# A change to a kernel

A Trainium2 kernel in Tile. Each change is traced through the code before it is run; then its result is given, and at the end why.

## The inputs

From the reference program:

~~~python
D_MODEL = 1024
BATCH = 1
SEQ = 2048
DEPTH = 1
PLE_DIM = 256
D_MIX = D_MODEL
M_HEADS = 4
M_HEAD_DIM = D_MIX // 2 // M_HEADS
M_WIDTH = M_HEADS * M_HEAD_DIM
CHUNK = 64
CONV_WIDTH = 4
F_BIAS_LO = 3.0
F_BIAS_HI = 6.0
A_HEADS = 4
A_HEAD_DIM = (D_MIX - M_WIDTH) // A_HEADS
A_QK_DIM = A_HEAD_DIM // 2
A_WIDTH = A_HEADS * A_HEAD_DIM
ROPE_THETA = 500000.0
ROPE_DIM = A_QK_DIM // 4
Q_BLOCK = 128
D_FF = 4 * D_MODEL
EPS = 1e-6
SPLIT_SIZES = (M_WIDTH, M_WIDTH, M_WIDTH, M_WIDTH, M_HEADS, M_HEADS, A_WIDTH, A_WIDTH, A_WIDTH)
D_IN = 4 * M_WIDTH + 2 * M_HEADS + 3 * A_WIDTH
kernel_name = 'hybrid_mlstm_diffattn_block'
_first_inputs = setup_inputs
_narrow_inputs = setup_inputs
~~~

The reference program's inputs, by name, type and shape:

~~~text
x: float32 [1, 2048, 1024]
p: float32 [1, 1, 2048, 256]
attn_norm_g: float32 [1, 1024]
w_in: float32 [1, 1024, 3592]
conv_w: float32 [1, 4, 1024]
conv_b: float32 [1, 1024]
igate_b: float32 [1, 4]
fgate_b: float32 [1, 4]
mlstm_norm_g: float32 [1, 512]
q_norm_g: float32 [1, 64]
k_norm_g: float32 [1, 64]
lambda_q1: float32 [1, 64]
lambda_k1: float32 [1, 64]
lambda_q2: float32 [1, 64]
lambda_k2: float32 [1, 64]
attn_sub_norm_g: float32 [1, 512]
w_out: float32 [1, 1024, 1024]
mlp_norm_g: float32 [1, 1024]
w_up: float32 [1, 1024, 4096]
w_down: float32 [1, 4096, 1024]
ple_norm_g: float32 [1, 1024]
w_ple_gate: float32 [1, 1024, 1024]
w_ple_proj: float32 [1, 256, 1024]
~~~

## The kernel

This version passes the check below. Parts that the changes do not touch are left out, as marked.

~~~python
from contextlib import ExitStack
import concourse.bass as bass
import concourse.tile as tile
from concourse import mybir
from concourse._compat import with_exitstack
F32 = mybir.dt.float32
F32R = mybir.dt.float32r
BF16 = mybir.dt.bfloat16
AF = mybir.ActivationFunctionType
ALU = mybir.AluOpType
AX = mybir.AxisListType
PSUM = bass.MemoryType.PSUM
DRAM = bass.MemoryType.DRAM
P = 128
D = 1024
S = 2048
KT = D // P
NH = 4
FF = 4096
EPS = 1e-6
T1 = 512
NT1 = S // T1
T2 = 1024
NT2 = S // T2
LAM_INIT = 0.8 - 0.6
QSC = 128.0 ** -0.5
NW, NR, NKT, LEAD = 8, 2, 4, 4
PACE = 0.85
KSD = 1
NKS = 2
FY = 1.2
AHEAD = 1
MOVES = [(("z", "s"), ("z", "ta")), (), (("ta", "s"),), (("z", "s"),)]
ORDER = [("a", 0), ("a", 1), ("a", 2), ("m", 0), ("m", 1), ("a", 3), ("m", 2), ("m", 3)]
@with_exitstack
def hybrid_block(ctx: ExitStack, tc: tile.TileContext, a: dict, out: bass.AP):
    nc = tc.nc
    const = ctx.enter_context(tc.tile_pool(name="const", bufs=1))
    dram = ctx.enter_context(tc.tile_pool(name="dram", bufs=1, space=DRAM))
    shared = ctx.enter_context(tc.tile_pool(name="shared", bufs=1))
    banks = Banks(ctx.enter_context(tc.tile_pool(name="banks", bufs=1, space=PSUM)))
    yT = [dram.tile([D, T2], F32, name=f"yT_d{i}") for i in range(NT2)]
    hd = dram.tile([D, T1], F32, name="h_d")
    qkdr = dram.tile([NH, NT1, P, 4, T1], F32, name="qk_d")
    vdr = dram.tile([NH // 2, NT1, P, 4, 2 * P], F32, name="v_d")
    wbuf = shared.tile([P, 2 * NW * 528], F32R, name="wbuf")
    ubuf = shared.tile([P, 16 * T1], F32R, name="ubuf")
    ybuf = shared.tile([P, 3 * 1024], F32R, name="ybuf")
    pre = shared.tile([P, T1], F32, name="pre")
    acc0 = shared.tile([P, T1], F32, name="acc0")
    rbuf = shared.tile([P, max(4096, 3072 + NR * 528)], F32, name="rbuf")
    ident = const.tile([P, P], F32, name="ident")
    identr = const.tile([P, P], F32R, name="identr")
    identb = const.tile([P, P], BF16, name="identb")
    masks = const.tile([P, 2, P], BF16, name="masksb")
    ones = const.tile([P, P], F32, name="ones")
    nc.vector.memset(ones, 1.0)
    negh = const.tile([P, 1], F32, name="negh")
    g23 = const.tile([P, 3, KT], F32, name="g23")
    nc.vector.memset(negh, -0.5)
    warm = const.tile([P, 1], F32, name="warm")
    nc.scalar.activation(warm, negh, AF.Copy)
    def split(raw, hi, lo, eng=nc.gpsimd):
        nc.scalar.activation(hi, raw, AF.Copy)
        eng.tensor_tensor(out=lo, in0=raw, in1=hi.bitcast(F32), op=ALU.subtract)
    nb = T1 // P
    def rstd_col(sq, pc, v):
        for b in range(nb):
            nc.tensor.matmul(pc[:, b:b + 1], lhsT=sq[:, b * P:(b + 1) * P], rhs=ones[:, 0:1], start=True, stop=True)
        nc.vector.tensor_scalar(out=v, in0=pc[:, 0:nb], scalar1=1.0 / D, scalar2=EPS, op0=ALU.mult, op1=ALU.add)
        nc.gpsimd.tensor_tensor(out=v, in0=v, in1=negh.broadcast_to([P, nb]), op=ALU.pow)
    def spread(v, pb, out_t):
        for b in range(nb):
            nc.vector.tensor_scalar(out=out_t[:, b * P:(b + 1) * P], in0=ident, scalar1=v[:, b:b + 1], scalar2=None,
                                    op0=ALU.mult)
        nc.tensor.matmul(pb, lhsT=ones, rhs=out_t, start=True, stop=True)
        nc.vector.tensor_copy(out_t, pb)
    phase1(tc, a, wbuf, ubuf, rbuf, banks, yT, hd, qkdr, vdr, ident, identr, identb, masks, ones, negh, split, rstd_col, spread, acc0)
    phase2(tc, a, wbuf, ubuf, rbuf, ybuf, pre, acc0, g23, banks, yT, hd, out, split, rstd_col, spread)
def cut(buf, base, *dims, cast=None):
    n = 1
    for d in dims:
        n *= d
    t = buf[:, base:base + n]
    if cast:
        t = t.bitcast(cast)
    if len(dims) == 2:
        t = t.rearrange("p (a b) -> p a b", a=dims[0])
    elif len(dims) == 3:
        t = t.rearrange("p (a b c) -> p a b c", a=dims[0], b=dims[1])
    return t
class Ring:
    def __init__(self, pool):
        self.pool = pool
        self.sets = {}
    def put(self, tag, tiles):
        self.sets[tag] = [tiles, 0]
    def tile(self, shape, dtype, tag=None, name=None, bufs=1):
        tag = tag or name
        if tag not in self.sets:
            b = self.pool.tile([shape[0], bufs] + list(shape[1:]), dtype, name=f"{tag}_r")
            self.put(tag, [b[:, i] for i in range(bufs)])
        e = self.sets[tag]
        t = e[0][e[1] % len(e[0])]
        e[1] += 1
        return t
def mm3(nc, ps, pairs, start=True, stop=True):
    n = len(pairs)
    for i, (lh, ll, rh, rl) in enumerate(pairs):
        nc.tensor.matmul(ps, lhsT=lh, rhs=rh, start=(start and i == 0), stop=False)
        nc.tensor.matmul(ps, lhsT=lh, rhs=rl, start=False, stop=False)
        nc.tensor.matmul(ps, lhsT=ll, rhs=rh, start=False, stop=(stop and i == n - 1))
class Banks:
    def __init__(self, pool):
        self.b = [pool.tile([P, T1], F32, name=f"bank{i}") for i in range(8)]
    def deal(self, **n):
        self.rings, self.at = {}, {}
        i = 0
        for k, c in n.items():
            self.rings[k] = self.b[i:i + c]
            self.at[k] = 0
            i += c
        assert i <= 8
    def move(self, src, dst):
        r = self.rings[src]
        k = self.at[src] % len(r)
        b = r[k]
        self.rings[src] = r[k + 1:] + r[:k]
        self.at[src] = 0
        d = self.rings[dst]
        k = self.at[dst] % len(d)
        self.rings[dst] = d[k:] + [b] + d[:k]
        self.at[dst] = 0
    def tile(self, shape, dtype, tag):
        r = self.rings[tag]
        t = r[self.at[tag] % len(r)]
        self.at[tag] += 1
        return cut(t[0:shape[0]], 0, *shape[1:], cast=None if dtype == F32 else dtype)
def phase1(tc, a, wbuf, ubuf, rbuf, ps, yT, hd, qkdr, vdr, ident, identr, identb, masks, ones, negh, split, rstd_col, spread, acc0):
    nc = tc.nc
    with ExitStack() as ctx:
        pool = lambda name, bufs=1, **k: ctx.enter_context(tc.tile_pool(name=name, bufs=bufs, **k))
        pa = Ring(pool("p1a"))
        pu = Ring(pool("p1u"))
        st = Ring(pool("p1s"))
        pm = Ring(pool("p1m"))
        pc = pool("p1c")
        pw = Ring(None)
        half = NW * 528
        for tag, base in (("whi", 0), ("wlo", half)):
            pw.put(tag, [cut(wbuf, base + i * 528, 2, 264) for i in range(NW)])
        pu.put("xk", [cut(rbuf, i * 1024, KT, P) for i in range(2)])
        pu.put("sq", [cut(rbuf, 2048, KT, P)])
        pw.put("wraw", [cut(rbuf, 3072 + i * 528, 2, 264) for i in range(NR)])
        gcol = pc.tile([P, KT], F32, name="gcol")
        nc.sync.dma_start(gcol, a["attn_g"])
        cw = pc.tile([P, 8, 4], F32, name="cw")
        cb = pc.tile([P, 8], F32, name="cb")
        gb = pc.tile([P, 8], F32, name="gb")
        small = pc.tile([P, 16], F32, name="small")
        mg, sg, le, nlam, mrow = small[:, 0:4], small[:, 4:8], small[:, 8:10], small[:, 10:11], small[0:1, 11:15]
        qkg = pc.tile([P, 2, 64], F32, name="qkg")
        rope = pc.tile([P, 16, 2, 16], F32, name="rope")
        def constants():
            nc.sync.dma_start(ident, a["ident"])
            nc.vector.tensor_copy(identr, ident)
            nc.vector.tensor_copy(identb, ident)
            nc.vector.tensor_tensor(out=sel, in0=ident[:, 0:16], in1=ident[:, 32:48], op=ALU.add)
            nc.sync.dma_start(cw, a["conv_w"])
            nc.sync.dma_start(cb, a["conv_b"])
# ... lines 171 to 180 left out
            mtmp = pa.tile([P, 2 * P], F32, tag="vs", name="vs", bufs=2).rearrange("p (a b) -> p a b", a=2)
            nc.sync.dma_start(mtmp, a["masks"])
            nc.vector.tensor_copy(masks, mtmp)
            lv = pa.tile([P, 2 * P], F32, tag="vs", name="vs", bufs=2).rearrange("p (a b) -> p a b", a=4)
            nc.sync.dma_start(lv, a["lam"].broadcast_to([P, 4, 64]))
            nc.vector.tensor_tensor(out=lv[:, 0:4:2], in0=lv[:, 0:4:2], in1=lv[:, 1:4:2], op=ALU.mult)
            nc.vector.tensor_reduce(out=le, in_=lv[:, 0:4:2], op=ALU.add, axis=AX.X)
            nc.scalar.activation(le, le, AF.Exp)
            nc.vector.tensor_tensor(out=nlam, in0=le[:, 1:2], in1=le[:, 0:1], op=ALU.subtract)
            nc.vector.tensor_scalar(out=nlam, in0=nlam, scalar1=LAM_INIT, scalar2=None, op0=ALU.subtract)
        sel = pc.tile([P, 16], F32R, name="sel")
        tail = pc.tile([P, 8, 3], F32, name="tail")
        nc.vector.memset(tail, 0.0)
        nc.vector.memset(mrow, 0.0)
        C1 = [pc.tile([P, 129], F32, name=f"C1_{h}") for h in range(NH)]
        w_in = a["w_in"]
        Uh = cut(ubuf, 0, 4, KT, P)
        Ul = cut(ubuf, 4096, 4, KT, P)
        gB = gcol.unsqueeze(2).broadcast_to([P, KT, P])
        pl = lambda t: t.rearrange("p a b -> p (a b)")
        def load_w(g, width, first=False):
            r = []
            for k in range(0, KT, 2):
                raw = pw.tile([P, 2, 264], F32, tag="wraw")[:, :, :width]
                hi = pw.tile([P, 2, 264], F32R, tag="whi")
                lo = pw.tile([P, 2, 264], F32R, tag="wlo")
                nc.sync.dma_start(raw, w_in[g, :, k:k + 2, :width])
                hi, lo = hi[:, :, :width], lo[:, :, :width]
                if first and k % 4 == 0:
                    nc.vector.tensor_copy(hi, raw)
                    nc.vector.tensor_tensor(out=lo, in0=raw, in1=hi.bitcast(F32), op=ALU.subtract)
                else:
                    split(raw, hi, lo)
                r += [(hi[:, i], lo[:, i]) for i in range(2)]
            return r
        wseq, wq = [], []
        for kind, j in ORDER:
            if kind == "a":
                wseq += [(8, 264)] + [(8 + g, 256) for g in range(1, 6)]
            else:
                wseq += [(g, 256) for g in (0, 1, 2, 3, 4, 5, 7, 6)]
        def next_w():
            while wseq and len(wq) < 1 + AHEAD:
                wq.append(load_w(*wseq.pop(0)))
            return wq.pop(0)
        def u_front(j, tb):
            if rcol[j] is None:
                rcol[j] = pc.tile([P, 2, 4], F32, name=f"rcol{j}")
                stats.add(j)
            xk = pu.tile([P, KT, P], F32, tag="xk", name="xk")
            start = j == 0 and tb == 0 and j in stats
            if start:
                for k in range(KT):
                    if k % 4 == 0:
                        nc.sync.dma_start(xk[:, k:k + 4], a["x_in"][0, :, k:k + 4])
                    if k == 0:
                        wq.append(load_w(*wseq.pop(0), True))
                    nc.scalar.activation(Uh[:, 0, k], xk[:, k], AF.Copy, scale=gcol[:, k:k + 1])
                    nc.vector.scalar_tensor_tensor(out=Ul[:, 0, k], in0=xk[:, k], scalar=gcol[:, k:k + 1],
                                                   in1=Uh[:, 0, k].bitcast(F32), op0=ALU.mult, op1=ALU.subtract)
            else:
                nc.sync.dma_start(xk, a["x_in"][4 * j + tb])
            acc = None
            if j in stats:
                sq = pu.tile([P, KT, P], F32, tag="sq", name="sq", bufs=1)
                acc = pu.tile([P, P], F32, tag="acc", name="acc", bufs=2)
                nc.scalar.activation(pl(sq), pl(xk), AF.Square)
                n = KT // 2
                while n:
                    o = sq[:, 0:n] if n > 1 else acc.unsqueeze(1)
                    (nc.gpsimd if j > 0 else nc.vector).tensor_tensor(out=o, in0=sq[:, 0:n], in1=sq[:, n:2 * n], op=ALU.add)
                    n //= 2
            if not start:
                nc.vector.tensor_tensor(out=xk, in0=xk, in1=gB, op=ALU.mult)
            return None if start else xk, acc
        def u_back(j, tb, xk, acc):
            if xk is not None:
                split(xk, Uh[:, tb], Ul[:, tb], nc.gpsimd if j and tb % 2 else nc.vector)
            if acc is not None:
                r = rcol[j]
                c = r[:, 0, tb:tb + 1]
                pr = ps.tile([P, 1], F32, "m")
                nc.tensor.matmul(pr, lhsT=acc, rhs=ones[:, 0:1], start=True, stop=True)
                nc.vector.tensor_scalar(out=c, in0=pr, scalar1=1.0 / D, scalar2=EPS, op0=ALU.mult, op1=ALU.add)
                nc.gpsimd.tensor_tensor(out=c, in0=c, in1=negh, op=ALU.pow)
                nc.vector.tensor_scalar(out=r[:, 1, tb:tb + 1], in0=c, scalar1=0.5, scalar2=None, op0=ALU.mult)
        def make_u(j, fronts):
            for tb in range(4):
                u_back(j, tb, *(fronts.pop(0) if fronts else u_front(j, tb)))
            stats.discard(j)
        stats = set()
        rcol = [None] * NT1
        todo = []
        def step_m(n=1):
            while n and todo:
                try:
                    next(todo[0])
                    n -= 1
                except StopIteration:
                    todo.pop(0)
        def flush_m():
            while todo:
                step_m()
        def nat(W, tb, n, z):
            prs = [(Uh[:, tb, k], Ul[:, tb, k], W[k][0][:, :n], W[k][1][:, :n]) for k in range(KT)]
            for q in range(2):
                mm3(nc, z[:, :n], prs[4 * q:4 * q + 4], q == 0, q == 1)
                step_m(1)
                yield 1.4
        def trn(W, m, z):
            b = slice(m * P, (m + 1) * P)
            prs = [(W[k][0][:, b], W[k][1][:, b], Uh[:, :, k], Ul[:, :, k]) for k in range(KT)]
            for q in range(4):
                mm3(nc, z.rearrange("p (a b) -> p a b", a=4), prs[2 * q:2 * q + 2], q == 0, q == 3)
                step_m(1)
                yield 1.4
        cols = [[] for _ in range(NT1)]
        def z_attn(j, ahead):
            late = []
            for g in range(6):
                n = 264 if g == 0 else 256
                if g == 5:
                    ahead()
                W = next_w()
                if g == 0:
                    G = pm.tile([P, 2, NH, 4], F32, tag="G", name="G", bufs=1)
                for tb in range(4):
                    z = ps.tile([P, T1], F32, "z")
# ... lines 309 to 314 left out
                    if g % 3 == 0:
                        vs = pa.tile([P, 2 * P], F32, tag="vs", name="vs", bufs=2)
                        nc.scalar.activation(vs, z[:, 0:256], AF.Copy, scale=r)
                        nc.sync.dma_start(vdr[g // 3, j, :, tb], vs)
                    else:
                        h = 2 * (g // 3) + g % 3 - 1
                        KS = qk_prep(nc, pa, st, 4 * j + tb, z, r, qkg, rope, negh, j < KSD)
                        late.append((KS, qkdr[h, j, :, :, tb * P:(tb + 1) * P]))
                    if len(late) >= NKS or (late and g % 3 == 0):
                        k_out(nc, pa, ps, identr, *late.pop(0), j < KSD)
                if g == 0:
                    todo.append(gates(tc, nc, pm, ps, G, mrow, ident, ones, cols[j]))
            for x in late:
                k_out(nc, pa, ps, identr, *x, j < KSD)
        def z_mlstm(j, ahead):
            rrow = pu.tile([P, T1], F32, tag="row", name="row", bufs=1)
            spread(rcol[j][:, 0], ps.tile([P, T1], F32, "m"), rrow)
            for h in range(NH):
                V1 = pm.tile([P, 4, 129], F32, tag="V1", name="V1", bufs=2)
                og = pm.tile([P, 4, P], F32, tag="og", name="og", bufs=2)
                qk = []
                def vo():
                    W = next_w()
                    for tb in range(4):
                        z = ps.tile([P, T1], F32, "z")
                        yield from nat(W, tb, 256, z)
                        nc.scalar.activation(V1[:, tb, 0:128], z[:, 0:128], AF.Copy, scale=rcol[j][:, 0, tb:tb + 1])
                        nc.scalar.activation(og[:, tb], z[:, 128:256], AF.Tanh, scale=rcol[j][:, 1, tb:tb + 1])
                    nc.vector.memset(V1[:, :, 128:129], 1.0)
                def qkt():
                    W = next_w()
                    for m in range(2):
                        z = ps.tile([P, T1], F32, "z")
                        yield from trn(W, m, z)
                        blk = 4 * m + h
                        zc = pm.tile([P, 3 + T1], F32, tag="zc", name="zc", bufs=2)
# ... lines 351 to 353 left out
                        cv = pm.tile([P, T1], F32, tag="cv", name="cv", bufs=1)
# ... lines 355 to 360 left out
                        th = pm.tile([P, T1], F32, tag="qT" if m == 0 else "kT", name="qkT", bufs=1)
                        nc.scalar.activation(th, cv, AF.Tanh)
                        nc.vector.scalar_tensor_tensor(out=th, in0=th, scalar=1.0, in1=cv, op0=ALU.add, op1=ALU.mult)
                        qk.append(th)
                for part in ((vo, qkt) if h < NH - 1 else (qkt, vo)):
                    if h == NH - 1 and part is vo:
                        ahead()
                    yield from part()
                todo.append(mlstm(tc, nc, pm, ps, st, j, h, qk[0], qk[1], V1, og, cols[j], C1[h], mg[:, h:h + 1], sel,
                                  ident, identb, masks, negh, yT))
        units = [(j, h, tb) for j in range(NT1) for h in range(NH) for tb in range(4)]
        done = set()
        def attention():
            KK, VV, YO, Q, F, B = {}, {}, {}, {}, {}, {}
            n = len(units)
            def load_q(u):
                j, h, tb = units[u]
                qt = pa.tile([P, 2, 2, 2 * P], F32R, tag="QT", name="QT", bufs=2)
                for e in range(2):
                    for d in range(2):
                        nc.sync.dma_start(qt[d * 64:(d + 1) * 64, e].bitcast(F32),
                                          qkdr[h, j, e * 64:(e + 1) * 64, 0:2, tb * P:(tb + 2) * P])
                Q[u] = Q[u + 1] = qt
            for u in range(n + 2):
                fg, bg = iter(()), iter(())
                v = u
                if v < n:
                    j, h, tb = units[v]
                    while j not in done:
                        yield 0.0
                    if v % 2 == 0:
# ... lines 392 to 398 left out
                    if tb == 0:
                        KK[h] = []
                        for jj in range(j + 1):
                            kt = pa.tile([P, 2, T1], F32R, tag="KT", name="kt", bufs=NKT)
                            nc.sync.dma_start(kt.bitcast(F32), qkdr[h, jj, :, 2:4])
                            KK[h].append(kt)
                    F[v] = []
                    fg = attn_front(nc, pa, ps, st, 4 * j + tb, Q.pop(v)[:, :, :, (tb % 2) * P:(tb % 2 + 1) * P], KK[h],
                                    nlam, identb, masks, F[v])
                v = u - 1
                if 0 <= v < n:
                    j, h, tb = units[v]
                    if tb == 0:
                        VV[h] = []
                        for jj in range(j + 1):
                            vt = pa.tile([P, 4, P], F32, tag="V", name="vt", bufs=4)
                            nc.sync.dma_start(vt, vdr[h // 2, jj, :, :, (h % 2) * P:(h % 2 + 1) * P])
                            VV[h].append(vt)
                    B[v] = []
                    bg = attn_back(nc, pa, ps, st, 4 * j + tb, h, F.pop(v), VV[h], ident, negh, B[v])
                live = [fg, bg]
                first = True
                for _ in range(LEAD):
                    for x in fg:
                        yield x
                        break
                while live:
# ... lines 426 to 430 left out
                    if first:
                        first = False
                        v = u - 2
                        if 0 <= v < n:
                            j, h, tb = units[v]
                            if tb == 0:
                                YO[h] = pa.tile([P, T1], F32, tag="yo", name="yo", bufs=1)
                            py = ps.tile([P, P], F32, "ta")
                            nc.tensor.transpose(py, B.pop(v)[0], ident)
                            nc.scalar.activation(YO[h][:, tb * P:(tb + 1) * P], py, AF.Copy, scale=sg[:, h:h + 1])
                            if tb == 3:
                                nc.sync.dma_start(yT[j // 2][(4 + h) * P:(5 + h) * P, (j % 2) * T1:(j % 2 + 1) * T1], YO[h])
        def first_out():
# ... lines 444 to 448 left out
            def load(m):
                raw = pw.tile([P, KT, P], F32, tag="oraw")
                hi = pw.tile([P, KT, P], F32R, tag="ohi")
                lo = pw.tile([P, KT, P], F32R, tag="olo")
                nc.sync.dma_start(raw, a["w_out"][m])
                split(raw, hi, lo)
                return hi, lo
            Y = []
            for k in range(KT):
                raw = pu.tile([P, T1], F32, tag="yraw")
# ... lines 459 to 464 left out
            W = [load(0), load(1)]
            for m in range(KT):
                hi, lo = W.pop(0)
                hm = pu.tile([P, T1], F32, tag="hm")
                nc.sync.dma_start(hm, a["xT"][m * P:(m + 1) * P, 0:T1])
                z = ps.tile([P, T1], F32, "z")
# ... lines 471 to 475 left out
                sq = pu.tile([P, T1], F32, tag="yraw") if m else acc0
# ... lines 477 to 482 left out
        def project():
            fronts = []
            for i, (kind, j) in enumerate(ORDER):
                if i == 0 or j != ORDER[i - 1][1]:
                    make_u(j, fronts)
                def ahead():
                    if i + 1 < len(ORDER) and ORDER[i + 1][1] != j:
                        fronts.extend(u_front(ORDER[i + 1][1], tb) for tb in range(2))
                yield from (z_mlstm if kind == "m" else z_attn)(j, ahead)
                if kind == "a":
                    done.add(j)
            yield from first_out()
        ps.deal(s=1, ta=1, z=4, m=2)
# ... lines 496 to 498 left out
        while 0 not in done:
# ... lines 500 to 525 left out
def gates(tc, nc, pm, ps, G, mrow, ident, ones, cols):
    g = lambda shape, nm: pm.tile(shape, F32, tag="g_" + nm, name="g_" + nm, bufs=1)
# ... lines 528 to 536 left out
    pt = ps.tile([P, 2, P], F32, "m")
# ... lines 538 to 546 left out
    p2 = ps.tile([1, 2, NH, 4], F32, "m")
    nc.tensor.matmul(p2[:, 0], lhsT=ml[:, 127:128], rhs=ident[0:16, 0:16], start=True, stop=True)
    nc.tensor.matmul(p2[:, 1], lhsT=b[:, 127:128], rhs=ident[0:16, 0:16], start=True, stop=True)
    mb = g([1, 2, NH, 4], "mb")
    nc.vector.tensor_copy(mb, p2)
# ... lines 552 to 560 left out
    p3 = ps.tile([16, 2], F32, "m")
    nc.tensor.matmul(p3[:, 0:1], lhsT=mpc_row.rearrange("p a b -> p (a b)"), rhs=ones[0:1, 0:1], start=True, stop=True)
    mc = g([16, 1], "mc")
    nc.vector.tensor_copy(mc, p3[:, 0:1])
    nc.vector.tensor_scalar(out=ml, in0=ml, scalar1=mc, scalar2=None, op0=ALU.max)
    X = q[:, 3]
# ... lines 567 to 570 left out
    X2 = pm.tile([P, P], F32R, tag="g_X", name="g_X", bufs=3)
    nc.vector.tensor_scalar(out=X2, in0=ident, scalar1=0.0, scalar2=None, op0=ALU.mult)
    nc.vector.tensor_copy(X2[0:16], X)
    nc.vector.tensor_tensor(out=X2[32:48], in0=X, in1=X2[0:16].bitcast(F32), op=ALU.subtract)
# ... lines 575 to 578 left out
    dg = g([16, 16], "dg")
    nc.vector.tensor_scalar(out=dg, in0=ident[0:16, 0:16], scalar1=wt[:, 127:128], scalar2=None, op0=ALU.mult)
    nc.vector.tensor_scalar(out=wt, in0=wt, scalar1=QSC, scalar2=None, op0=ALU.mult)
    yield
    p4 = ps.tile([P, 5, 16], F32, "m")
    for i in range(4):
        nc.tensor.transpose(p4[:, i], q[:, i], ident[0:16, 0:16])
    nc.tensor.matmul(p4[:, 4], lhsT=ones[0:16], rhs=dg, start=True, stop=True)
    ct = pm.tile([P, 5, 16], F32, tag="g_ct", name="g_ct", bufs=3)
    nc.vector.tensor_copy(ct, p4)
    cols.extend((X2, ct))
    yield
def mlstm(tc, nc, pm, ps, st, j, h, qT, kT, V1, og, cols, C1, mg, sel, ident, identb, masks, negh, yT):
    X, ct = cols
    N1 = pm.tile([P, 4, 129], F32, tag="N1", name="N1", bufs=1)
    ss = st.tile([P, 4], F32, tag="mss", name="mss", bufs=4)
    for c in range(4):
        r = h * 4 + c
        sl = slice(c * P, (c + 1) * P)
        first = j == 0 and c == 0
        p1 = ps.tile([P, 3, P], F32, "m")
        nc.tensor.matmul(p1[:, 0], lhsT=sel[:, r:r + 1].broadcast_to([P, P]), rhs=X, start=True, stop=False)
        nc.tensor.matmul(p1[:, 0], lhsT=identb, rhs=masks[:, 1], start=False, stop=True)
        nc.tensor.matmul(p1[:, 1], lhsT=kT[:, sl], rhs=qT[:, sl], start=True, stop=True)
        nc.tensor.transpose(p1[:, 2], kT[:, sl], ident)
        Dm = pm.tile([P, P], F32, tag="Dm", name="Dm", bufs=2)
        nc.scalar.activation(Dm, p1[:, 0], AF.Exp, bias=ct[:, 0, r:r + 1])
        nc.vector.scalar_tensor_tensor(out=Dm, in0=p1[:, 1], scalar=QSC, in1=Dm, op0=ALU.mult, op1=ALU.mult)
        kw = pm.tile([P, P], F32, tag="kw", name="kw", bufs=2)
# ... lines 608 to 610 left out
        p2 = ps.tile([P, 3, 129], F32, "m")
        nc.tensor.matmul(p2[:, 0], lhsT=Dm, rhs=V1[:, c], start=True, stop=True)
        if not first:
            nc.tensor.matmul(p2[:, 1], lhsT=qT[:, sl], rhs=C1, start=True, stop=True)
        nc.tensor.matmul(p2[:, 2], lhsT=kw, rhs=V1[:, c], start=True, stop=True)
        if first:
            nc.vector.tensor_copy(N1[:, c], p2[:, 0])
            nc.vector.tensor_copy(C1, p2[:, 2])
        else:
            I1 = pm.tile([P, 129], F32, tag="I1", name="I1", bufs=1)
# ... lines 621 to 623 left out
        scr = pm.tile([P, P], BF16, tag="scr", name="scr", bufs=1)
        nc.scalar.activation(scr, N1[:, c, 0:128], AF.Square, accum_out=ss[:, c:c + 1])
        yield
    dd = st.tile([P, 4], F32, tag="mdd", name="mdd", bufs=4)
# ... lines 628 to 630 left out
    nc.vector.scalar_tensor_tensor(out=dd, in0=dd, scalar=EPS, in1=dd, op0=ALU.mult, op1=ALU.mult)
    nc.vector.scalar_tensor_tensor(out=ss, in0=ss, scalar=1.0 / P, in1=dd, op0=ALU.mult, op1=ALU.add)
    nc.gpsimd.tensor_tensor(out=ss, in0=ss, in1=negh.broadcast_to([P, 4]), op=ALU.pow)
    for c in range(4):
        nc.scalar.activation(N1[:, c, 0:128], N1[:, c, 0:128], AF.Copy, scale=ss[:, c:c + 1])
        nc.vector.scalar_tensor_tensor(out=og[:, c], in0=og[:, c], scalar=1.0, in1=N1[:, c, 0:128],
                                       op0=ALU.add, op1=ALU.mult)
# ... lines 638 to 640 left out
    py = ps.tile([P, 4, P], F32, "m")
    for c in range(4):
        nc.tensor.transpose(py[:, c], og[:, c], ident)
    yo = pm.tile([P, T1], F32, tag="yo", name="yo", bufs=1)
    nc.scalar.activation(yo, py.rearrange("p a b -> p (a b)"), AF.Copy, scale=mg)
    nc.sync.dma_start(yT[j // 2][h * P:(h + 1) * P, (j % 2) * T1:(j % 2 + 1) * T1], yo)
    yield
def qk_prep(nc, pa, st, i, z, r, qkg, rope, negh, on_dve):
    flat = lambda t: t.rearrange("p a b -> p (a b)")
    qn = pa.tile([P, 4, 64], F32, tag="qn", name="qn", bufs=3)
    nc.scalar.activation(flat(qn), z[:, 0:256], AF.Copy, scale=r)
    fresh = "qscr" not in pa.sets
    scr = pa.tile([P, 4, 65], F32, tag="qscr", name="qscr", bufs=1)
    if fresh:
        nc.vector.memset(scr[:, :, 64:65], 64.0 * EPS)
    rn = st.tile([P, 4], F32, tag="rn", name="rn", bufs=4)
    nc.scalar.activation(scr[:, :, 0:64], z[:, 0:256].rearrange("p (a b) -> p a b", a=4), AF.Square, scale=r)
    nc.vector.tensor_reduce(out=rn, in_=scr, op=ALU.add, axis=AX.X)
    nc.gpsimd.tensor_tensor(out=rn, in0=rn, in1=negh.broadcast_to([P, 4]), op=ALU.pow)
    for e in range(4):
        nc.vector.scalar_tensor_tensor(out=qn[:, e], in0=qn[:, e], scalar=rn[:, e:e + 1], in1=qkg[:, e // 2],
# ... lines 662 to 664 left out
    t1 = pa.tile([P, 4, 16], F32, tag="t1", name="t1", bufs=2)
    t2 = pa.tile([P, 4, 16], F32, tag="t2", name="t2", bufs=2)
# ... lines 667 to 670 left out
    KS = pa.tile([P, 4, 2, 64], F32R, tag="KS", name="KS", bufs=NKS)
    if on_dve:
        nc.vector.tensor_copy(KS[:, :, 0], qn)
    else:
        nc.scalar.activation(KS[:, :, 0], qn, AF.Copy)
    nc.vector.tensor_tensor(out=KS[:, :, 1], in0=qn, in1=KS[:, :, 0].bitcast(F32), op=ALU.subtract)
    return KS
def k_out(nc, pa, ps, identr, KS, dst, on_dve):
    pk = ps.tile([P, 4, P], F32R, "m")
    for m in range(4):
        nc.tensor.transpose(pk[:, m], KS[:, m].rearrange("p a b -> p (a b)"), identr)
    ks = pa.tile([P, 4, P], F32R, tag="kst", name="kst", bufs=2)
    if on_dve:
        nc.vector.tensor_copy(ks, pk.bitcast(F32))
    else:
        nc.scalar.activation(ks, pk.bitcast(F32), AF.Copy)
    nc.sync.dma_start(dst, ks.bitcast(F32))
def attn_front(nc, pa, ps, st, i, QT, KK, nlam, identb, masks, out):
    ncol = (i + 1) * P
    sizes = [T1] * (ncol // T1) + ([ncol % T1] if ncol % T1 else [])
    chunks = []
    c0 = 0
    for n in sizes:
        chunks.append((c0, n))
        c0 += n
    nch = len(chunks)
    PP = []
    lp = st.tile([P, 2, 4], F32, tag="lp", name="lp", bufs=3)
    mxp = st.tile([P, 2, 4], F32, tag="mxp", name="mxp", bufs=3)
    mx = st.tile([P, 2], F32, tag="mx", name="mx", bufs=3)
    for m in range(2):
        row, sps = [], []
        for ci, (c0, n) in enumerate(chunks):
            Sp = ps.tile([P, T1], F32, "s")
            rhs = KK[c0 // T1][:, m, 0:n]
            nc.tensor.matmul(Sp[:, 0:n], lhsT=QT[:, 0, m], rhs=rhs, start=True, stop=False)
            if ci == nch - 1:
                nc.tensor.matmul(Sp[:, n - P:n], lhsT=identb, rhs=masks[:, 0], start=False, stop=False)
            nc.tensor.matmul(Sp[:, 0:n], lhsT=QT[:, 1, m], rhs=rhs, start=False, stop=True)
            nc.vector.tensor_reduce(out=mxp[:, m, ci:ci + 1], in_=Sp[:, 0:n], op=ALU.max, axis=AX.X)
            sps.append(Sp)
            if ci < nch - 1:
                yield 0.43
        nc.vector.tensor_reduce(out=mx[:, m:m + 1], in_=mxp[:, m, 0:nch], op=ALU.max, axis=AX.X)
        nc.vector.tensor_scalar(out=mx[:, m:m + 1], in0=mx[:, m:m + 1], scalar1=-0.125, scalar2=None, op0=ALU.mult)
        for ci, (c0, n) in enumerate(chunks):
            pp = pa.tile([P, T1], F32, tag=f"PP{m}", name="pp", bufs=4 * (2 - m))
            nc.scalar.activation(pp[:, 0:n], sps[ci][:, 0:n], AF.Exp, bias=mx[:, m:m + 1], scale=0.125,
                                 accum_out=lp[:, m, ci:ci + 1])
            row.append(pp)
        PP.append(row)
        yield 0.43
    ll = st.tile([P, 2], F32, tag="ll", name="ll", bufs=4)
    nc.vector.tensor_reduce(out=ll, in_=lp[:, :, 0:nch], op=ALU.add, axis=AX.X)
    sc = st.tile([P, 2], F32, tag="sc", name="sc", bufs=3)
    nc.vector.reciprocal(sc[:, 0:1], ll[:, 1:2])
    nc.vector.scalar_tensor_tensor(out=sc[:, 0:1], in0=ll[:, 0:1], scalar=nlam, in1=sc[:, 0:1], op0=ALU.mult, op1=ALU.mult)
    for ci, (c0, n) in enumerate(chunks):
        A = PP[0][ci]
# ... lines 730 to 732 left out
def attn_back(nc, pa, ps, st, i, h, front, VV, ident, negh, out):
    chunks, PP, ll = front
    ats = []
    for ci, (c0, n) in enumerate(chunks):
        A = PP[ci]
        pt = ps.tile([P, T1], F32, "ta")
        for b in range(n // P):
            nc.tensor.transpose(pt[:, b * P:(b + 1) * P], A[:, b * P:(b + 1) * P], ident)
        at = pa.tile([P, T1], F32, tag="at", name="at", bufs=4)
        if ci % 4 < 3:
            nc.scalar.activation(at[:, :n], pt[:, :n], AF.Copy)
        else:
            nc.vector.tensor_copy(at[:, :n], pt[:, :n])
        ats.append(at)
        yield 0.11 * (n // P)
    po = ps.tile([P, P], F32, "ta")
    for kb in range(i + 1):
        if kb and kb % 4 == 0:
            yield 0.88
        nc.tensor.matmul(po, lhsT=ats[kb // 4][:, (kb % 4) * P:(kb % 4 + 1) * P], rhs=VV[kb // 4][:, kb % 4],
                         start=(kb == 0), stop=(kb == i))
    y = pa.tile([P, P], F32, tag="ya", name="ya", bufs=2)
    nc.scalar.activation(y, po, AF.Copy)
    ss = st.tile([P, 2], F32, tag="ass", name="ass", bufs=3)
    scr = pa.tile([P, P], BF16, tag="ascr", name="ascr", bufs=1)
    nc.scalar.activation(scr, y, AF.Square, accum_out=ss[:, 0:1])
    nc.vector.scalar_tensor_tensor(out=ss[:, 1:2], in0=ll[:, 0:1], scalar=EPS, in1=ll[:, 0:1], op0=ALU.mult, op1=ALU.mult)
    nc.vector.scalar_tensor_tensor(out=ss[:, 0:1], in0=ss[:, 0:1], scalar=1.0 / P, in1=ss[:, 1:2], op0=ALU.mult, op1=ALU.add)
    nc.gpsimd.tensor_tensor(out=ss[:, 0:1], in0=ss[:, 0:1], in1=negh, op=ALU.pow)
    nc.gpsimd.tensor_scalar(out=y, in0=y, scalar1=ss[:, 0:1], scalar2=None, op0=ALU.mult)
    out.append(y)
    yield 0.5
def phase2(tc, a, wbuf, ubuf, rbuf, ybuf, pre, acc0, g23, banks, yT, hd, out, split, rstd_col, spread):
    nc = tc.nc
    NP = FF // (2 * P)
    with ExitStack() as ctx:
        pool = lambda name, bufs=1, **k: ctx.enter_context(tc.tile_pool(name=name, bufs=bufs, **k))
        pc = pool("p2")
        pt = pacc = pw = ph = pact = Ring(pc)
        banks.deal(x=4, mm=4)
        pw.put("rawx", [cut(rbuf, 0, 4, T1)])
        pw.put("rawo", [cut(rbuf, i * 1024, 2, T1) for i in range(2)])
        pw.put("raw", [rbuf[:, 2048 + i * T1:2048 + (i + 1) * T1] for i in range(2)])
        pw.put("w", [cut(wbuf, i * 1024, 2, T1) for i in range(6)])
        pc.tile([P, 96], F32, name="gap")
        us = pc.tile([P, 20, 2, T1], F32R, name="U_r")
        ops = [us[:, i] for i in range(20)] + [cut(wbuf, (6 + i) * 1024, 2, T1) for i in range(2)]
        ops += [cut(ubuf, (2 + i) * 1024, 2, T1) for i in range(6)]
        Y11, Y21, T2o, T3o, Y22, T1o, T4o = (ops[4 * i:4 * i + 4] for i in range(7))
        more = pc.tile([P, 4, T1], F32, name="tmp_r")
        pt.put("pre", [pre])
        pt.put("tmp", [rbuf[:, 3072 + i * T1:3072 + (i + 1) * T1] for i in range(2)] + [more[:, i] for i in range(4)] + [pre])
        pact.put("act", [cut(ybuf, i * 1024, 2, T1) for i in range(3)] + [cut(ubuf, i * 1024, 2, T1) for i in range(2)])
        acc2 = pc.tile([P, T1], F32, name="acc2")
        pacc.put("acc2", [acc0, acc2])
        g2, g3 = g23[:, 0:2], g23[:, 2]
        nc.sync.dma_start(g2[:, 0], a["mlp_g"])
        nc.vector.tensor_scalar(out=g2[:, 1], in0=g2[:, 0], scalar1=-1.0, scalar2=None, op0=ALU.mult)
        nc.sync.dma_start(g3, a["ple_g"])
        def act():
            return pact.tile([P, 2, T1], F32R, tag="act")
        def tmp():
            return pt.tile([P, T1], F32, tag="tmp")
        def psum(tag="mm"):
            return banks.tile([P, T1], F32, tag)
        def tt(out, x, y, op, eng=nc.vector):
            eng.tensor_tensor(out=out, in0=x, in1=y, op=op)
        def halves(t, raw, eng=nc.gpsimd):
            split(raw, t[:, 0], t[:, 1], eng)
        def slot():
            return pw.tile([P, 2, T1], F32R, tag="w")
        blocks = lambda s: [(s[:, 0, i * P:(i + 1) * P], s[:, 1, i * P:(i + 1) * P]) for i in range(4)]
        def wsplit(raw):
            s = slot()
            halves(s, raw)
            return blocks(s)
        def wload(src):
            raw = pw.tile([P, T1], F32, tag="raw")
            nc.sync.dma_start(raw, src.rearrange("p a b -> p (a b)"))
            return wsplit(raw)
        def wload8(src):
            raw = pw.tile([P, 2, T1], F32, tag="rawo")
            nc.sync.dma_start(raw.rearrange("p a b -> p (a b)"), src.rearrange("p a b -> p (a b)"))
            i = pw.sets["w"][1] % 6
            if i == 5:
                return wsplit(raw[:, 0]) + wsplit(raw[:, 1])
            v = cut(wbuf, i * 1024, 2, 2, T1)
            split(raw, v[:, :, 0], v[:, :, 1])
            return blocks(slot()) + blocks(slot())
        def prod(p, w, o, start=True, stop=True, on=False):
            n = len(w)
            for i, ((wh, wl), t) in enumerate(zip(w, o)):
                uh, ul = t[:, 0], t[:, 1]
                for q, (l, r) in enumerate(((wh, uh), (wh, ul), (wl, uh))):
                    nc.tensor.matmul(p, lhsT=l, rhs=r, start=start and i == q == 0, stop=stop and i == n - 1 and q == 2,
                                     skip_group_check=on)
        class Pair:
            def __init__(self, src):
                raw = pw.tile([P, 4, T1], F32, tag="rawx")
# ... lines 832 to 847 left out
            def second(self, sink):
# ... lines 849 to 855 left out
                w = wsplit(x12)
                prod(self.a, w, Y21, start=False, on=True)
                sink(0, 0, self.a, tmp())
                w = wsplit(x22)
                prod(self.c, w, T4o, start=False, on=True)
                t = tmp()
                tt(t, self.c, self.u2, ALU.add)
                sink(1, 0, t, t)
                tt(x12, x12, s2, ALU.subtract)
                w = wsplit(x12)
                prod(d, w, Y22, start=False, on=True)
                tt(self.u2, d, self.u2, ALU.add)
                sink(0, 1, self.u2, self.u2)
        def square(acc, h, first):
            if first:
                nc.scalar.activation(acc, h, AF.Square)
            else:
                sq = tmp()
                nc.scalar.activation(sq, h, AF.Square)
                tt(acc, acc, sq, ALU.add, nc.gpsimd)
        def stat(acc, tag="mm"):
            v = pacc.tile([P, 4], F32, tag="rs4", name="rs4", bufs=2)
            rstd_col(acc, psum(tag), v)
            spread(v, psum(tag), acc)
            return acc
        def scaled(out, h, g):
            nc.scalar.activation(out, h, AF.Copy, scale=g)
        def gained(t, h, g):
            nc.scalar.activation(t[:, 0], h, AF.Copy, scale=g)
            stt(t[:, 1], h, g, t[:, 0].bitcast(F32), ALU.mult, ALU.subtract)
        def load_y(hf, j, k0=0, n=KT):
            y = []
            for k in range(k0, k0 + n):
                y.append((T2o + T3o)[k] if j == 0 else act() if k < 5 else (Y22[3], T1o[3], T4o[3])[k - 5])
                raw = pt.tile([P, T1], F32, tag="pre") if hf == 0 and k < 3 else tmp()
                nc.sync.dma_start(raw, yT[hf][k * P:(k + 1) * P, j * T1:(j + 1) * T1])
                halves(y[-1], raw, nc.vector)
            return y
        Ynext = None
        def stt(out, x, s, y, op0, op1):
            nc.vector.scalar_tensor_tensor(out=out, in0=x, scalar=s, in1=y, op0=op0, op1=op1)
        for hf in range(NT2):
            tj = lambda j: slice(hf * T2 + j * T1, hf * T2 + (j + 1) * T1)
            H = [[None, None] for _ in range(KT)]
            accs = [pacc.tile([P, T1], F32, tag="acc2") for _ in range(2)]
            order = [q + 4 * i for q in range(4) for i in range(2)]
            def residual(m, j, y):
                hm = H[m][j] = ph.tile([P, T1], F32, tag="h", name="h", bufs=16)
                nc.sync.dma_start(hm, a["xT"][m * P:(m + 1) * P, tj(j)])
                p = psum()
                prod(p, wload8(a["w_out"][m]), y)
                tt(hm, p, hm, ALU.add)
                square(accs[j], hm, m == 0)
            def first_half(m):
                gained((Y11 if m < 4 else Y21)[m % 4], H[m][0], g2[:, 0, m:m + 1])
            if hf == 0:
                Y = load_y(0, 1)
            else:
# ... lines 914 to 918 left out
                Y = Ynext[1]
            for m in order:
                if hf == 0:
                    hm = H[m][0] = ph.tile([P, T1], F32, tag="h", name="h", bufs=16)
                    nc.sync.dma_start(hm, hd[m * P:(m + 1) * P])
                residual(m, 1, Y)
                if hf == 0:
# ... lines 926 to 928 left out
                if m < 4:
# ... lines 930 to 932 left out
                    stt(t1, H[m][0], gm, hg, ALU.mult, ALU.add)
                else:
                    if q < 3:
                        halves(T1o[q], t1, nc.vector)
# ... lines 937 to 947 left out
            R = []
            def up_sink(hid, make):
                def sink(i, j, src, t):
                    o = make()
                    hid[(i, j)] = o
                    stt(t, src, 0.0, R[j], ALU.max, ALU.mult)
                    nc.scalar.activation(t, t, AF.Square)
                    halves(o, t, nc.vector)
                return sink
            def down(p, hid, q):
                w = wload(a["w_down"][p, q])
                for mi in range(2):
                    m = q + 4 * mi
                    for j in range(2):
                        ps = psum()
                        prod(ps, w[2 * mi:2 * mi + 2], [hid[(i, j)] for i in range(2)])
                        tt(H[m][j], ps, H[m][j], ALU.add)
            hids = []
            for p in range(NP):
# ... lines 967 to 973 left out
                dead = [T2o[3], T3o[3], T2o[2], T3o[2]]
                pr.second(up_sink(hid, act if p < NP - 1 else lambda: dead.pop(0)))
                hids.append(hid)
            accs3 = [pacc.tile([P, T1], F32, tag="acc2") for _ in range(2)]
            PT = [T4o[0:2], T4o[2:4]]
# ... lines 979 to 988 left out
                def part(x, mi, j):
                    if x == 0:
                        pss[(mi, j)] = psum()
                    prod(pss[(mi, j)], ws[x][2 * mi:2 * mi + 2], [hids[x - 2][(i, j)] for i in range(2)], x == 0, x == 1)
# ... lines 993 to 1027 left out
def kernel(**inputs):
# ... lines 1029 to 1057 left out
    masks = np.stack([np.where(q_[None, :] > q_[:, None], -1e30, 0.0),
                      np.where(q_[:, None] > q_[None, :], -1e30, 0.0)], 1).astype(np.float32)
    def stat(m, nm):
        return ca(m.reshape(KT, P, nm, P).transpose(2, 1, 0, 3))
    def quad(m, n):
        return ca(m.reshape(2, 4, P, n, 2, P).transpose(3, 2, 4, 0, 1, 5).reshape(n, P, 4, 4, P))
# ... lines 1064 to 1089 left out
    for name, v in arr.items():
        arrays[f"in_{name}_dram"] = v
        aps[name] = nc.dram_tensor(f"in_{name}_dram", v.shape, mybir.dt.from_np(v.dtype), kind="ExternalInput").ap()
    out = nc.dram_tensor("out_0_dram", (D, S), F32, kind="ExternalOutput").ap()
# ... lines 1094 to 1098 left out
~~~

## The check

Each version is built for the chip and then run in the instruction-level simulator with its race detector on. The run must end, and the outputs must be finite and agree with the reference within bounds. A version can fail by a data race, a semaphore race, a deadlock, NaN or inf, wrong values, a read of memory that it has not written, or a refusal by the build. The simulator fills memory that was never written with NaN and refuses most reads of bytes that still belong to an earlier tile. Tile gives a tile its slot at its first write; tiles of one tag take their slots in the order in which the code first writes them, while other ready work may be reordered; a deadlock over slots is found when the kernel is built. The race detector takes semaphore waits and drains, with what follows from them, as order. Queue order serves between TensorE's matmuls and transposes, except in the row-tile case below; on another engine it does not order a compute instruction's write after an earlier compute instruction's read, whatever the distance. It also counts as data races, when nothing orders them, two engines on one PSUM bank and 32-partition quadrant, reads included; two matmuls from different row tiles of one tiling mode into one bank and quadrant; and two Pool instructions in which different Q7 cores both read or both write the same 16 partitions, the cores being counted from each operand's start partition. A wait on an engine's compute instruction covers its earlier compute instructions. Most reads of SBUF or PSUM bytes last written under another tensor's name are refused, padding included.

## Change 1, to the kernel above

~~~diff
--- before.py
+++ after.py
@@ -43,6 +43,7 @@
     hd = dram.tile([D, T1], F32, name="h_d")
     qkdr = dram.tile([NH, NT1, P, 4, T1], F32, name="qk_d")
     vdr = dram.tile([NH // 2, NT1, P, 4, 2 * P], F32, name="v_d")
+    wsd = dram.tile([14, KT // 2, P, 4, 264], F32, name="ws_d")
     wbuf = shared.tile([P, 2 * NW * 528], F32R, name="wbuf")
     ubuf = shared.tile([P, 16 * T1], F32R, name="ubuf")
     ybuf = shared.tile([P, 3 * 1024], F32R, name="ybuf")
@@ -75,7 +76,7 @@
                                     op0=ALU.mult)
         nc.tensor.matmul(pb, lhsT=ones, rhs=out_t, start=True, stop=True)
         nc.vector.tensor_copy(out_t, pb)
-    phase1(tc, a, wbuf, ubuf, rbuf, banks, yT, hd, qkdr, vdr, ident, identr, identb, masks, ones, negh, split, rstd_col, spread, acc0)
+    phase1(tc, a, wbuf, ubuf, rbuf, banks, yT, hd, qkdr, vdr, wsd, ident, identr, identb, masks, ones, negh, split, rstd_col, spread, acc0)
     phase2(tc, a, wbuf, ubuf, rbuf, ybuf, pre, acc0, g23, banks, yT, hd, out, split, rstd_col, spread)
 def cut(buf, base, *dims, cast=None):
     n = 1
@@ -136,7 +137,7 @@
         t = r[self.at[tag] % len(r)]
         self.at[tag] += 1
         return cut(t[0:shape[0]], 0, *shape[1:], cast=None if dtype == F32 else dtype)
-def phase1(tc, a, wbuf, ubuf, rbuf, ps, yT, hd, qkdr, vdr, ident, identr, identb, masks, ones, negh, split, rstd_col, spread, acc0):
+def phase1(tc, a, wbuf, ubuf, rbuf, ps, yT, hd, qkdr, vdr, wsd, ident, identr, identb, masks, ones, negh, split, rstd_col, spread, acc0):
     nc = tc.nc
     with ExitStack() as ctx:
         pool = lambda name, bufs=1, **k: ctx.enter_context(tc.tile_pool(name=name, bufs=bufs, **k))
@@ -146,9 +147,7 @@
         pm = Ring(pool("p1m"))
         pc = pool("p1c")
         pw = Ring(None)
-        half = NW * 528
-        for tag, base in (("whi", 0), ("wlo", half)):
-            pw.put(tag, [cut(wbuf, base + i * 528, 2, 264) for i in range(NW)])
+        pw.put("ws", [cut(wbuf, i * 1056, 2, 2, 264) for i in range(NW)])
         pu.put("xk", [cut(rbuf, i * 1024, KT, P) for i in range(2)])
         pu.put("sq", [cut(rbuf, 2048, KT, P)])
         pw.put("wraw", [cut(rbuf, 3072 + i * 528, 2, 264) for i in range(NR)])
@@ -198,27 +197,41 @@
         Ul = cut(ubuf, 4096, 4, KT, P)
         gB = gcol.unsqueeze(2).broadcast_to([P, KT, P])
         pl = lambda t: t.rearrange("p a b -> p (a b)")
-        def load_w(g, width, first=False):
+        kept, late_st = set(), []
+        flat4 = lambda t: t.bitcast(F32).rearrange("p a b c -> p (a b) c")
+        def store_w(lag):
+            while len(late_st) > lag:
+                ws, g, k, n = late_st.pop(0)
+                nc.sync.dma_start(wsd[g, k // 2, :, :, :n], flat4(ws)[:, :, :n])
+        def load_w(g, width, keep, first=False):
             r = []
             for k in range(0, KT, 2):
+                ws = pw.tile([P, 2, 2, 264], F32R, tag="ws")
+                hi, lo = ws[:, 0, :, :width], ws[:, 1, :, :width]
+                if g in kept:
+                    nc.sync.dma_start(flat4(ws)[:, :, :width], wsd[g, k // 2, :, :, :width])
+                    r += [(hi[:, i], lo[:, i]) for i in range(2)]
+                    continue
                 raw = pw.tile([P, 2, 264], F32, tag="wraw")[:, :, :width]
-                hi = pw.tile([P, 2, 264], F32R, tag="whi")
-                lo = pw.tile([P, 2, 264], F32R, tag="wlo")
                 nc.sync.dma_start(raw, w_in[g, :, k:k + 2, :width])
-                hi, lo = hi[:, :, :width], lo[:, :, :width]
                 if first and k % 4 == 0:
                     nc.vector.tensor_copy(hi, raw)
                     nc.vector.tensor_tensor(out=lo, in0=raw, in1=hi.bitcast(F32), op=ALU.subtract)
                 else:
                     split(raw, hi, lo)
                 r += [(hi[:, i], lo[:, i]) for i in range(2)]
+                if keep:
+                    late_st.append((ws, g, k, width))
+                store_w(2)
+            if keep:
+                kept.add(g)
             return r
         wseq, wq = [], []
         for kind, j in ORDER:
             if kind == "a":
-                wseq += [(8, 264)] + [(8 + g, 256) for g in range(1, 6)]
+                wseq += [(8 + g, 256 if g else 264, j == (0 if g >= 3 else 1)) for g in range(6)]
             else:
-                wseq += [(g, 256) for g in (0, 1, 2, 3, 4, 5, 7, 6)]
+                wseq += [(g, 256, j == 0) for g in (0, 1, 2, 3, 4, 5, 7, 6)]
         def next_w():
             while wseq and len(wq) < 1 + AHEAD:
                 wq.append(load_w(*wseq.pop(0)))
@@ -759,7 +772,7 @@
     nc.vector.scalar_tensor_tensor(out=ss[:, 1:2], in0=ll[:, 0:1], scalar=EPS, in1=ll[:, 0:1], op0=ALU.mult, op1=ALU.mult)
     nc.vector.scalar_tensor_tensor(out=ss[:, 0:1], in0=ss[:, 0:1], scalar=1.0 / P, in1=ss[:, 1:2], op0=ALU.mult, op1=ALU.add)
     nc.gpsimd.tensor_tensor(out=ss[:, 0:1], in0=ss[:, 0:1], in1=negh, op=ALU.pow)
-    nc.gpsimd.tensor_scalar(out=y, in0=y, scalar1=ss[:, 0:1], scalar2=None, op0=ALU.mult)
+    nc.vector.tensor_scalar(out=y, in0=y, scalar1=ss[:, 0:1], scalar2=None, op0=ALU.mult)
     out.append(y)
     yield 0.5
 def phase2(tc, a, wbuf, ubuf, rbuf, ybuf, pre, acc0, g23, banks, yT, hd, out, split, rstd_col, spread):
~~~

### Trace

1. The diff, hunk by hunk.
 - A new DRAM tile `wsd` of [14, 4, 128, 4, 264] F32.
 - `wsd` is passed to `phase1`, in both the call and the signature.
 - The tags `whi` and `wlo` and the name `half` go. One tag `ws` has NW = 8 cuts of `wbuf`, each [P, 2, 2, 264].
 - `load_w` gains `keep`. A group in `kept` is loaded from `wsd`; other groups are split, and kept ones are queued in `late_st`, which `store_w(2)` drains.
 - `wseq` entries become triples.
 - In `attn_back` the last scaling of `y` moves from Pool to Vector.

2. Space and shapes. `cut(wbuf, i * 1056, 2, 2, 264)` takes 2·2·264 = 1056 elements. Eight of them end at 8448, and `wbuf` holds 2·8·528 = 8448, so the ring fills the buffer exactly. `cut` with three dims gives [P, 2, 2, 264], `ws[:, 0, :, :width]` is [P, 2, width], and `hi[:, i]` is [P, width], as `nat` and `trn` expect. `flat4(ws)` is [P, 4, 264], matching `wsd[g, k // 2]`. The group index runs from 0 to 7 and from 8 to 13, which is 14. `wsd` is about 30 MB of DRAM, small against the 24 GiB that the Trainium skill's overview gives a core pair.

3. Does the call in `u_front` still bind its arguments? `load_w(*wseq.pop(0), True)` now passes (8, 264, False, True), so `keep` is False and `first` is True. `next_w` passes triples. Both bind correctly.

4. Could a left-out line still use `half`, `whi` or `wlo`? Lines 444 to 448 of `first_out` are left out and probably set up the tags `oraw`, `ohi` and `olo`. What they name cannot be seen, so nothing is rested on them.

5. Which groups are kept, and when? In "a" entries, groups 8 to 10 keep at j = 1 and groups 11 to 13 at j = 0. In "m" entries all keep at j = 0. `ORDER` is a0, a1, a2, m0, m1, a3, m2, m3. The load sequence, numbered from n = 0, is:
 - n = 0 to 2: groups 8, 9, 10 of a0, raw, not kept.
 - n = 3 to 5: groups 11, 12, 13 of a0, raw, kept.
 - n = 6 to 8: groups 8, 9, 10 of a1, raw, kept.
 - n = 9 to 11: groups 11, 12, 13 of a1, read from `wsd`.
 - n = 12 to 17: all six groups of a2, read from `wsd`.
 - n = 18 to 25: m0, raw, kept.
 `next_w` pops `wseq` in this order; `AHEAD` only moves how early a load is issued.

6. The lag of the stores, first trips. In n = 3, k = 0 and k = 2 are appended and `store_w(2)` finds lengths 1 and 2, so nothing is stored. At k = 4 the length is 3 and (11, 0) goes out. At k = 6, (11, 2) goes out. (11, 4) and (11, 6) stay queued.
 In n = 4 the appends push those two out at k = 0 and k = 2. Likewise n = 5 leaves (13, 4) and (13, 6), and n = 6 stores them. Do the queued slots survive that long? Each load takes four slots, alternating slots 0–3 and 4–7. Load n = 3 uses 4–7, n = 4 uses 0–3, and n = 5 takes 4–7 after n = 4 has emitted the stores. While every following load is raw, the lag closes on the line `store_w(2)`.

7. A middle trip, at the turn from raw to stored. After n = 8, group 10 of a1, the queue holds (10, 4) and (10, 6), in slots 2 and 3, since n = 8 uses slots 0–3. `kept.add(g)` has already added 10. The next load, n = 9, has g = 11 in `kept`: the branch issues its DMA, extends `r` and reaches `continue`. `store_w(2)` stands after that `continue`, in the same loop body, so it is skipped. No code after the loop drains the queue, and no changed hunk outside `load_w` calls `store_w`. Being a new name, it cannot be called from an unchanged left-out line either.

8. How long do those two stay queued? n = 9 to 17 are all in `kept`: groups 11 to 13 since a0, groups 8 to 10 since a1. None reaches `store_w`. The first later raw load is n = 18, group 0 of m0. At its k = 0 the append makes the length 3 and (10, 4) is popped then.

9. Who reads `wsd[10, 2]` and `wsd[10, 3]` before that? Load n = 14, group 10 of a2. For k = 4 it issues `nc.sync.dma_start(flat4(ws)[:, :, :width], wsd[g, k // 2, :, :, :width])` with g = 10 and k // 2 = 2, and for k = 6 with 3. The only writer of `wsd` is `store_w`, and its calls for these two blocks come later in the code, at n = 18. Tile follows dependencies from the traced accesses, so the later store is ordered after this read, not before it. The bytes are therefore unwritten when read. `wsd[10, 0]` and `wsd[10, 1]` were stored in n = 8, so half of the group is good and half is uninitialised.

10. The stores that do come late carry wrong bytes. Slots 2 and 3 are refilled by n = 10 (group 12 of a1), n = 12, n = 14 and n = 16. At n = 18, whose own k = 4 has not yet come at k = 0, slot 2 holds group 12 of a2. That would be written as `wsd[10, 2]`, and a3 would read it. This would be a value fault, but it follows the one in step 9.

11. The same at the end of m0. After n = 25, group 6, its blocks k = 4 and k = 6 stay queued; every load of m1, a3, m2 and m3 is from `kept`, so they are never stored. m1 reads `wsd[6, 2]` and `wsd[6, 3]` unwritten. This is a second instance of the fault, met after a2.

12. Widths: group 8 stores and reads 264 columns, the others 256 on both sides, so no unwritten column is read in stored blocks. The DMA into an F32R tile through a F32 bitcast carries already rounded values, as `kt.bitcast(F32)` does.

13. The Vector `tensor_scalar` on `y`: both operands are in SBUF, the scalar is a [P, 1] F32 column, and the Pool `pow` that writes `ss[:, 0:1]` is a tracked dependency. The operation is legal, and Tile puts the wait in.

14. Weighing. The read in step 9 is certain on every schedule, because the store is created after the read. It is met in a2, before the wrong late bytes of step 10 and before the second instance of step 11. The memory is filled with NaN, so NaN would follow into the z products if the read itself were let through; the first fault is the read of unwritten DRAM. The forecast is a failure by a read of memory never written.

Verdict before the run: it reads memory that it has not written, or goes out of bounds (chance of passing: 3 in 100).

### Result

The version produced NaN or inf.

~~~text
NonfiniteError: ws_d_79 has 131072 nan elements, 100%
~~~

## Trying a fix

Step 9 found this fault: the 131072 elements are 128·4·256, one whole block of `ws_d` read before its store. A repair must drain `late_st` when a load from `wsd` begins, before slots 2 and 3 are refilled; that place also covers step 11.

~~~diff
--- before.py
+++ after.py
@@ -210,4 +210,5 @@
                 hi, lo = ws[:, 0, :, :width], ws[:, 1, :, :width]
                 if g in kept:
+                    store_w(0)
                     nc.sync.dma_start(flat4(ws)[:, :, :width], wsd[g, k // 2, :, :, :width])
                     r += [(hi[:, i], lo[:, i]) for i in range(2)]
~~~

At n = 9, k = 0 the two stores of group 10 read slots 2 and 3 while that load takes slots 4 to 7. The first load of m1 likewise drains group 6. Every block is then stored before its first read, with its own bytes, and later calls find the queue empty. No space is added. The remaining risk is a fault that the NaN read hid, in left-out lines or in ordering on the DRAM tile. Chance of passing: 90 in 100.

The patched version passed the check.

The run confirms that draining `late_st` at the first stored read ends the NaN, with no fault behind it in the simulator; it was not run on a chip. The patch cures the fault: each block is stored before its first read. It gives up only the lag of the last two stores at each turn. One `store_w(0)` before the loop, under `if g in kept:`, would serve too. The "must" above was too strict about the place: the drain may come anywhere after the blocks are split, if it comes before their first reads and before their slots are refilled, for instance just before `kept.add(g)`. The move of `y` to Vector was not tested alone.

## Why change 1 failed

The rule comes from the code: a block of `wsd` may be read only after its store has been issued, yet a group enters `kept` before its last two stores are, and the branch that reads does not drain `late_st`. Before the change every load split its own raw block from `w_in`, so no load depended on an earlier store.

A chip would be harmed: a2 would use whatever DRAM held, and the later store, sent after the slots were refilled, would put group 12's weights into group 10's place for a3.

The trace in hindsight. Steps 7 to 9 decided it: the queue left at two, the `continue` before `store_w(2)`, and a2's read of group 10. Step 14 found the right read but forecast its report as a read of memory never written; the check reported it as NaN, and in the DRAM tile itself rather than in the z products. The 100% rules out a partly stored block. The overwritten slots of step 10 and the group 6 blocks of step 11 did not show, as the first fault stopped the check. The patched version has neither, because the first stored read after each turn empties the list. The doubt in step 4 about left-out lines is settled: the patched version shares them and passed.

To carry over. When stores are delayed in a queue and a set marks blocks as stored, check at each switch from writing to reading that every block still queued is stored before its own first read, and before its slot is refilled.
